# A change to a kernel

A Trainium2 kernel in raw Bass. Each change is traced through the code before it is run; then its result is given, and at the end why.

## The inputs

From the reference program:

~~~python
D_MODEL = 1024
BATCH = 1
SEQ = 256
DEPTH = 2
N_MEM = 256
HEAD_DIM = 64
SWA_HEADS = 8
SWA_KV_HEADS = 2
SWA_GROUP = SWA_HEADS // SWA_KV_HEADS
WINDOW = 128
SB_HEADS = 8
SB_BLOCK = 128
HGRN_HEAD_DIM = 128
HGRN_HEADS = D_MODEL // HGRN_HEAD_DIM
HGRN_CHUNK = 32
XA_HEADS = 4
XA_HEAD_DIM = D_MODEL // XA_HEADS
D_FF = 128 * ((8 * D_MODEL // 3 + 127) // 128)
CONV_WIDTH = 3
ROPE_THETA = 10000.0
EPS = 1e-6
N_EVEN = (DEPTH + 1) // 2
N_ODD = DEPTH // 2
SWA_Q_W = SWA_HEADS * HEAD_DIM
SWA_KV_W = SWA_KV_HEADS * HEAD_DIM
SB_W = SB_HEADS * HEAD_DIM
AB_IN = SWA_Q_W + 2 * SWA_KV_W + 3 * SB_W
AB_OUT = SWA_Q_W + SB_W
N_MIXERS = 2
POOL_WINDOWS = (2, 4, 8, 16)
POOL_GROUPS = len(POOL_WINDOWS)
POOL_GROUP_DIM = D_MODEL // POOL_GROUPS
N_HEADS = 16
N_KV_GROUPS = 4
HEADS_PER_GROUP = N_HEADS // N_KV_GROUPS
HEAD_DIM_2 = D_MODEL // N_HEADS
Q_DIM = N_HEADS * HEAD_DIM_2
KV_DIM = N_KV_GROUPS * HEAD_DIM_2
N_BRANCHES = 3
CMP_STRIDE = 16
CMP_BLOCK = 2 * CMP_STRIDE
def setup_inputs(seed=0):
    out = dict(first_inputs(seed))
    for name, value in second_inputs(seed + 1).items():
        if name != "x":
            out[name + "_2"] = value
    return out
def setup_inputs(seed=0):
    import zlib
    import numpy as np
    out = dict(_drawn_inputs(seed))
    spreads = {}
    factors = {'norm_cross': 8.0,
     'norm_mem': 5.31,
     'swa_q_norm': 5.954,
     'swa_k_norm': 7.579,
     'hgrn_o_norm': 3.441,
     'xa_q_norm': 8.0,
     'xa_k_norm': 7.681,
     'nsa_pe_k_2': 23.017,
     'nsa_pe_v_2': 3.737,
     'swa_sinks': 8.0}
    for name, (base, spread) in spreads.items():
        noise = np.random.default_rng([zlib.crc32(name.encode()), seed]).standard_normal(out[name].shape)
        drawn = base * np.exp(spread * noise) if base else spread * noise
        out[name] = __import__('jax').numpy.asarray(drawn.astype(out[name].dtype))
    for name, factor in factors.items():
        out[name] = (out[name] * factor).astype(out[name].dtype)
    return out
~~~

## The kernel

This version passes the check below. Parts that the changes do not touch are left out, as marked.

~~~python
from contextlib import ExitStack
import concourse.bass as bass
import numpy as np
from concourse import mybir
F32 = mybir.dt.float32
F32R = mybir.dt.float32r
I32 = mybir.dt.int32
U32 = mybir.dt.uint32
ALU = mybir.AluOpType
ACT = mybir.ActivationFunctionType
AX = mybir.AxisListType.X
P = 128
T = 256
D = 1024
NB = D // P
BLK = T
SLOT = 16 * P
QUARTERS = 4
BANKS = 3
RAWS = 6
DEPTH = 4
FF = 22
MOE_FF = 28
EXPERTS = 8
HALF = MOE_FF // 2
ALPHA = 4.0 ** 0.25
NCMP = 15
# ... lines 28 to 41 left out
    for layer in range(2):
# ... lines 43 to 61 left out
PHASES, PER_EXPERT, SLOTS = plan()
# ... lines 63 to 66 left out
CONST = {}
# ... lines 68 to 84 left out
def build(nc, stream, x_in, mem_in, pos_in, params, consts, stage_consts, w1_in, out):
    ctx = ExitStack()
    with ctx:
# ... lines 88 to 90 left out
        def sb(name, cols, dt=F32):
            at = used[0]
            used[0] = at + (cols * 4 + 31) // 32 * 32
            t = nc.alloc_sbuf_tensor_at(name, [P, cols], dt, offset=at)
            placed[name] = at
            return t
        def over(name, first, cols, dt=F32, skip=0):
            return nc.alloc_sbuf_tensor_at(name, [P, cols], dt, offset=placed[first] + skip * 4)
        def sem(name):
            return ctx.enter_context(nc.semaphore(name))
        raw = [sb(f"raw{i}", SLOT) for i in range(RAWS)]
        wlo = [over(f"wlo{i}", f"raw{i}", SLOT, F32R) for i in range(RAWS)]
        whi = [sb(f"whi{i}", SLOT, F32R) for i in range(DEPTH)]
# ... lines 104 to 111 stand in the diff
        par = sb("par", N_PARAM)
        stage = sb("stage", 1024)
        zero = sb("zero", P, F32R)
        small = sb("small", 640)
        idx = sb("idx", 16, U32)
        few = sb("few", 1, I32)
        work = sb("work", 52 * BLK)
        probs_t = over("probs_t", "ahi", 2048)
        hg_values = over("hg_values", "ahi", 2048)
        hg_d0 = over("hg_d0", "ahi", 2048, skip=2048)
        hg_d1 = over("hg_d1", "ahi", 2048, skip=4096)
        mask_r = over("mask_r", "stage", 512, F32R)
        few_r = over("few_r", "work", 12288, F32R)
        ident_r = over("ident_r", "const", P, F32R)
        rope_tmp = over("rope_tmp", "alo", 4 * BLK)
        sb_z = over("sb_z", "alo", 3072)
        sb_t = over("sb_t", "ahi", 1536, skip=2048)
        ps = ctx.enter_context(nc.psum_tensor("ps", [P, 8, 512], F32))
        assert used[0] <= nc.sbuf_base, (used[0], nc.sbuf_base)
        def C(name, a=0, n=None):
            at, size = CONST[name]
            return const[:, at + a:at + (size if n is None else a + n)]
        def R(name, a=0, n=1):
            return par[:, PARAM[name][0] + a:PARAM[name][0] + a + n]
        def W(block, n=1):
            return work[:, block * BLK:(block + n) * BLK]
        def Wc(col, n):
            return work[:, col:col + n]
# ... lines 140 to 143 left out
        def r3(ap, b):
            return ap.rearrange("p (b c) -> p b c", b=b)
        raw_loaded = [sem(f"raw_loaded{i}") for i in range(RAWS)]
        hi_ready = sem("hi_ready")
        lo_ready = [sem(f"lo_ready{i}") for i in range(RAWS)]
        slot_used = sem("slot_used")
        banks_drained = sem("banks_drained")
        gate_act = sem("gate_act")
        act_ready = sem("act_ready")
# ... lines 153 to 174 left out
        rstd_ready = sem("rstd_ready")
# ... lines 176 to 180 left out
        h_ready = sem("h_ready")
# ... lines 182 to 305 left out
        SWA_U, XA_U, NSA_U = 0, (4, 6), 8
# ... lines 307 to 315 left out
        CMP_LANE = 66
        CMP_COLS = (20 * BLK, 24 * BLK)
# ... lines 318 to 353 left out
        def xa_bank(pair):
            return 4 + 2 * pair
        def mem_hi(c):
            return alo[:, c * BLK:(c + 1) * BLK]
        def mem_lo(c):
            return alo[:, (8 + c) * BLK:(9 + c) * BLK] if c < 6 else ahi[:, (2 + c) * BLK:(3 + c) * BLK]
# ... lines 360 to 369 left out
        def breaking_drained(u):
            return 2 * u + 2
        def o_bank(kind, o):
# ... lines 373 to 379 stand in the diff
            return (g % BANKS, (g + 1) % BANKS) if pair == 0 else ((g + 2) % BANKS, 3)
        def value_source(g):
            for name, (source, step) in VALUE_SOURCES.items():
# ... lines 383 to 389 left out
        def source_of(g):
# ... lines 391 to 395 left out
            for layer in range(2):
                s = g - PHASES[f"kv{layer}"].g
# ... lines 398 to 405 left out
        def wait_lo(eng, g, e=0):
            eng.wait_ge(lo_ready[g % RAWS], e * (PER_EXPERT // RAWS) + (g // RAWS + 1))
# ... lines 408 to 411 left out
        def _(sp):
# ... lines 413 to 419 left out
            sp.dma_start(Wc(10752, 256).bitcast(I32), pos_in).then_inc(positions_loaded, 16)
            for k in range(2, RAWS):
                sp.dma_start(raw[k][:, :], stream[source_of(k)]).then_inc(raw_loaded[k], 16)
            def load(g, source):
                sp.wait_ge(slot_used, g + (1 - RAWS))
                sp.dma_start(raw[g % RAWS][:, :], stream[source]).then_inc(raw_loaded[g % RAWS], 16)
# ... lines 426 to 428 left out
            def load_values(g, source, step, half):
                sp.wait_ge(slot_used, g + (1 - RAWS))
                two = stream[source:source + 2 * step].rearrange("(two s) p (b h x) -> p b two s h x", s=step, b=2, h=2)[:, :, :, 0, half]
                sp.dma_start(raw[g % RAWS][:, :].rearrange("p (b two x) -> p b two x", two=2, b=2), two).then_inc(raw_loaded[g % RAWS], 16)
# ... lines 433 to 438 left out
            with sp.Fori(0, EXPERTS) as e:
                for g in range(FIRST, FIRST + PER_EXPERT):
                    sp.wait_ge(slot_used, e * PER_EXPERT + (g + 1 - RAWS))
                    at, half = expert_slot(g)
                    to = raw[g % RAWS]
                    if half is None:
                        sp.dma_start(to[:, :], stream[e * PER_EXPERT + at]).then_inc(raw_loaded[g % RAWS], 16)
                    else:
                        two = stream[bass.ds(e * PER_EXPERT + at, 2)].rearrange("two p (b h x) -> p b two h x", b=2, h=2)
                        sp.dma_start(to[:, :].rearrange("p (b two x) -> p b two x", b=2, two=2), two[:, :, :, half]).then_inc(
# ... lines 449 to 456 left out
        def _(pool):
            def split_lo(g, e=0, odd=0):
                pool.wait_ge(hi_ready, e * PER_EXPERT + (g + 1))
                nc.gpsimd.tensor_tensor(wlo[g % RAWS][:, :], raw[g % RAWS][:, :], whi[hi_at(g, odd)][:, :].bitcast(F32),
                                        ALU.subtract).then_inc(lo_ready[g % RAWS], 1)
# ... lines 462 to 474 left out
        def _(act):
            chain = [0]
            def link(ins):
                chain[0] += 1
                ins.then_inc(act_step, 1)
                act.wait_ge(act_step, chain[0])
            def split_hi(g, e=0, odd=0):
                act.wait_ge(raw_loaded[g % RAWS], e * (16 * PER_EXPERT // RAWS) + 16 * (g // RAWS + 1))
                if g >= DEPTH:
                    act.wait_ge(slot_used, e * PER_EXPERT + (g - DEPTH + 1))
                nc.scalar.activation(whi[hi_at(g, odd)][:, :], raw[g % RAWS][:, :], ACT.Copy).then_inc(hi_ready, 1)
# ... lines 486 to 493 left out
            def norm_act(n, count, eps):
                act.wait_ge(sums_ready, n + 1)
                link(nc.scalar.activation(rstd[:, :], ps[:, 7, 0:BLK], ACT.Ln, scale=1.0 / count, bias=eps_ap(eps)))
                nc.scalar.activation(rstd[:, :], rstd[:, :], ACT.Exp, scale=-0.5).then_inc(rstd_ready, 1)
            def round_quarter(c, src):
                nc.scalar.activation(hh[:, c * 512:(c + 1) * 512], src[:, c * 512:(c + 1) * 512], ACT.Copy).then_inc(hi_done, 1)
# ... lines 500 to 539 left out
            def softmax_act(kind, u0, between=None):
                if between is not None:
                    between[-1]()
                us = units(kind)
                for step in range(len(us) + 2):
# ... lines 545 to 547 left out
                    if step >= 2:
                        u = u0 + step - 2
                        nk = P * key_tiles(kind, us[step - 2][1])
                        act.wait_ge(pt_ready, u + 1)
                        at_least(act, pv_done, u - 1)
                        nc.scalar.activation(r3(PT[u % 2], 4)[:, :, 0:nk], r3(banks(2), 4)[:, :, 0:nk], ACT.Copy).then_inc(pt_copied, 1)
                    if between is not None and step in between:
# ... lines 555 to 561 stand in the diff
                        for s in range(ph.n):
                            if before_last is not None and i == 3 and s == ph.n - 1:
                                before_last()
# ... lines 565 to 584 stand in the diff
                act.dma_start(W(24, 8), mem_in).then_inc(mem_loaded, 16)
                def mem_squares():
                    act.wait_ge(mem_loaded, 16 * (layer + 1))
# ... lines 588 to 591 left out
                def key_squares():
                    act.wait_ge(banks_drained, kv.e + 4)
# ... lines 594 to 599 left out
                def keep_last_values():
                    act.wait_ge(slot_used, kv.g + 12)
                    act.wait_ge(banks_drained, kv.e + 10)
                    nc.scalar.activation(W(26, 2), ps[:, value_banks(f"kv{layer}", 1)[0], :], ACT.Copy).then_inc(banks_drained, 1)
                def keep_turned(pair):
                    u = u0 + pair
                    act.wait_ge(pt_ready, u + 1)
                    nc.scalar.activation(PT[u % 2], banks(xa_bank(pair)), ACT.Copy).then_inc(pt_copied, 1)
# ... lines 608 to 664 left out
            xa_act(0, "ab_out")
            rms_act(3)
            def hg_input():
# ... lines 668 to 674 stand in the diff
            act.wait_ge(hg_lb, 1)
            nc.scalar.activation(small[:, 416:432], small[:, 400:416], ACT.Exp).then_inc(hg_lb_exp, 1)
            hg = PHASES["hg_in"]
# ... lines 678 to 699 left out
            for s in range(hg.n):
                if s in (9, 11):
                    pair = s // 2 - 4
                    act.wait_ge(slot_used, hg.g + s + 1)
# ... lines 704 to 719 left out
                if s == 9:
                    act.wait_ge(hg_s, 3)
                    nc.scalar.activation(HG_A[:, :, 1, :], r3(banks(4), 8), ACT.Copy).then_inc(hg_a, 1)
# ... lines 723 to 725 left out
            nc.scalar.activation(W(24, 8), W(24, 8), ACT.Silu).then_inc(hg_gate, 1)
# ... lines 727 to 752 left out
            out_rstd(3)
            out_round(2)
            out_round(3)
# ... lines 756 to 762 stand in the diff
                                     ACT.Copy).then_inc(pool_first, 1)
            for g in range(QUARTERS):
                act.wait_ge(pool_mixed, g + 1)
                round_quarter(g, hf)
                nc.scalar.activation(x[:, g * 512:(g + 1) * 512], x[:, g * 512:(g + 1) * 512], ACT.Copy, scale=ALPHA).then_inc(pool_scaled, 1)
            split_phase("pool")
# ... lines 769 to 775 stand in the diff
                nc.scalar.activation(small[:, 64:160], ps[:, 7, 0:96], ACT.Sigmoid).then_inc(gates_ready, 1)
            def cmp_hidden_silu():
                act.wait_ge(cmp_bias, 1)
                hidden = [ps[:, 7, 128 + 128 * br:192 + 128 * br].rearrange("p (g n) -> p g n", g=4)[:, :, 0:NCMP] for br in range(2)]
                nc.scalar.activation(small[:, 160:220].rearrange("p (g n) -> p g n", g=4), hidden[0], ACT.Silu, bias=small[:, 280:281])
                nc.scalar.activation(CMP_V.rearrange("p (g n) -> p g n", g=4)[:, :, 0:NCMP], hidden[1], ACT.Silu,
# ... lines 782 to 798 left out
            def few_keep_hi(e, q):
                act.wait_ge(few_turned, e * HALF + (q + 1))
                nc.scalar.activation(few_act(ahi, q), ps[:, 7, 0:2 * P], ACT.Copy).then_inc(few_act_hi, 1)
            def few_keep_y(e):
                act.wait_ge(slot_used, e * PER_EXPERT + (FIRST + PER_EXPERT))
# ... lines 804 to 808 left out
            def few_expert(e):
                for part in range(2):
                    gu, down = PHASES[f"moe_gu{part}"], PHASES[f"moe_down{part}"]
                    for s in range(gu.n):
# ... lines 813 to 816 left out
                        if s % 2:
                            act.wait_ge(slot_used, e * PER_EXPERT + (gu.g + s + 1))
                            act.wait_ge(few_tok, e * HALF + (q + 1))
                            nc.scalar.activation(few_gate(q), ps[:, q % 2, 0:2 * P], ACT.Silu).then_inc(gate_act, 1)
# ... lines 821 to 836 left out
            with act.Else():
                def expert(e, odd):
                    for part in range(2):
                        gu, down = PHASES[f"moe_gu{part}"], PHASES[f"moe_down{part}"]
                        for s in range(gu.n):
                            bank = pair_bank(part * HALF + s)
                            act.wait_ge(slot_used, e * PER_EXPERT + (gu.g + (s | 1) + 1))
                            act.wait_ge(act_ready, e * (2 * HALF) + (gu.a + s - 2))
                            nc.scalar.activation(Wc(512 * ((part * HALF + s) % 4), BLK), ps[:, bank, 0:BLK], ACT.Silu).then_inc(gate_act, 1)
# ... lines 846 to 852 left out
        def _(pe):
# ... lines 854 to 862 left out
            def keep_warm(bank, n):
                for _ in range(n):
                    mm(ps[:, bank, 0:BLK], zero[:, :], zero[:, :].unsqueeze(1).to_broadcast([P, 2, P]), start=True, stop=True)
            def proj_slot(ph, s, e=0, h=None, odd=0, idle=0, norm=None, first=0, src=None):
                g, bank = ph.g + s, (ph.g + s) % BANKS
                hi, lo = whi[hi_at(g, odd)], wlo[g % RAWS]
                wait_lo(pe, g, e)
                if ph.e + s > 2:
                    pe.wait_ge(banks_drained, e * (2 * HALF) + (ph.e + s - 2))
                if norm is not None:
                    keep_warm(bank, 6)
                    pe.wait_ge(rstd_ready, norm + 1)
                keep_warm(bank, idle)
                waits = h is not None and s == first
                by_rows = [(b, c) for b in range(2) for c in range(NB)]
                for b, c in sorted(by_rows, key=lambda bc: bc[1]) if waits else by_rows:
                    if waits and b == 0 and c % 2 == 0:
                        pe.wait_ge(h_ready, QUARTERS * (h - 1) + c // 2 + 1)
                    w = slice((b * NB + c) * P, (b * NB + c + 1) * P)
                    x_hi, x_lo = (t[:, c * BLK:(c + 1) * BLK] for t in (hh, hl)) if src is None else src(c)
# ... lines 883 to 888 stand in the diff
                hi, lo = whi[hi_at(g)], wlo[g % RAWS]
                wait_lo(pe, g)
                if half == 0:
                    pe.wait_ge(banks_drained, ph.e + s - (2 if pair else 1))
                by_in = lambda t, c: t[:, :].rearrange("p (b two c n) -> p c b two n", b=2, two=2, c=NB // 2)[:, c]
                for tt in range(2):
                    to = ps[:, value_banks(name, pair)[tt], :].rearrange("p (two b n) -> p b two n", two=2, b=2)
                    for c in range(NB // 2):
                        n = half * (NB // 2) + c
                        x_hi, x_lo = (t[:, n * BLK:(n + 1) * BLK] for t in (hh, hl)) if src is None else src(n)
                        tokens = slice(tt * P, (tt + 1) * P)
                        last = split_x(to, x_hi[:, tokens], x_lo[:, tokens], by_in(hi, c), by_in(lo, c),
                                       start=half == 0 and c == 0, stop=half == 1 and c == NB // 2 - 1)
                last.then_inc(slot_used, 1)
            def proj_pe(name, h, then=None, idle=0, norm=None):
# ... lines 904 to 911 left out
            def down_slot(ph, s, a0, e=0, odd=0):
                g = ph.g + s
                hi, lo = whi[hi_at(g, odd)], wlo[g % RAWS]
                wait_lo(pe, g, e)
                for c in range(2):
                    m = slice((2 * s + c) * BLK, (2 * s + c + 1) * BLK)
                    pe.wait_ge(act_ready, e * (2 * HALF) + (a0 + 2 * s + c + 1))
                    for b in range(NB):
                        w = slice((c * NB + b) * P, (c * NB + b + 1) * P)
                        last = split_mm(ps[:, 3 + b // 2, (b % 2) * BLK:(b % 2 + 1) * BLK], hi[:, w], lo[:, w], ahi[:, m], alo[:, m],
                                        False, False, skip_group_check=True)
                last.then_inc(slot_used, 1)
            def down_last(ph, s, a0):
                g = ph.g + s
                hi, lo = whi[hi_at(g)], wlo[g % RAWS]
                wait_lo(pe, g)
                pe.wait_ge(act_ready, a0 + 2 * s + 2)
                for b in range(NB):
# ... lines 930 to 934 left out
                    if b % 2:
                        last.then_inc(acc_ready if b < NB - 1 else slot_used, 1)
            def acc_zero(start, stop):
                for b in range(4):
                    last = mm(ps[:, 3 + b, :], zero[:, :], zero[:, :].unsqueeze(1).to_broadcast([P, 4, P]), start=start, stop=stop,
                              skip_group_check=True)
                return last
            def sums_pe(src, bank, wait):
# ... lines 943 to 969 left out
            def layer_norm_pe(i, mean, idle):
                mean()
                keep_warm(7, idle)
                norm_pe(8 + i)
            def ffn_pe(layer, h, norm, idle):
                at_least(pe, acc_drained, QUARTERS * layer)
                for i in range(4):
                    ph = PHASES[f"ffn{layer}_{i}"]
# ... lines 978 to 984 stand in the diff
                            acc_zero(True, False)
                        for s in range(ph.n):
                            if i == 3 and s == ph.n - 1:
# ... lines 988 to 990 left out
            def turn(dst, src):
                return nc.tensor.transpose(dst, src, ident)
            def softmax_pe(kind, u0, o0, q_at, k_at, v_at, cmp=None, between=None):
                us = units(kind)
                branches = 2 if kind == "nsa" else 1
                for step in range(len(us) + 4):
# ... lines 997 to 1027 left out
                    if step >= 4:
# ... lines 1029 to 1045 left out
                        for h in range(4):
                            at = 2 * place(kind, h)
                            for kt in range(kts):
                                last = mm(out_at(h), v_at(g, h, kt, br), pt[:, (at + kt) * P:(at + kt + 1) * P],
                                          start=(h < 2 and kt == 0 and br == 0 and cmp is None), stop=(kt == kts - 1 and br == branches - 1),
                                          skip_group_check=True)
                        last.then_inc(pv_done, 1)
            def xa_pe(layer, h):
                kv, u0 = PHASES[f"kv{layer}"], XA_U[layer]
                mem = lambda c: (mem_hi(c), mem_lo(c))
# ... lines 1056 to 1060 left out
                def scores(pair):
                    pe.wait_ge(heads_ready, 2 + 2 * layer + pair)
# ... lines 1063 to 1068 left out
                def turn_probs(pair):
                    u = u0 + pair
                    pe.wait_ge(probs_ready, u + 1)
                    for n in range(8):
                        last = turn(ps[:, xa_bank(pair) + n // 4, (n % 4) * P:(n % 4 + 1) * P], PROBS[u % 3][:, n * P:(n + 1) * P])
                    last.then_inc(pt_ready, 1)
                def products(pair):
                    u = u0 + pair
                    pe.wait_ge(pt_copied, u + 1)
                    pe.wait_ge(banks_drained, kv.e + 10 + 2 * pair)
                    for hl_ in range(2):
                        for qt in range(2):
                            for eb in range(2):
                                b, n = 2 * hl_ + eb, 2 * (2 * hl_ + qt)
                                for kt in range(2):
                                    last = mm(ps[:, xa_bank(pair) + b // 2, (b % 2) * 256 + qt * P:(b % 2) * 256 + (qt + 1) * P],
                                              Wc(6144 + kt * 1024 + (2 * (2 * pair + hl_) + eb) * P, P),
# ... lines 1086 to 1097 stand in the diff
                        pe.wait_ge(key_squares_folded, layer + 1)
                        head_sums_of(W(32, 8), range(4), 4)
                    if s == 6:
# ... lines 1101 to 1124 left out
            def token_rstd():
                pe.wait_ge(rstd_ready, 1)
# ... lines 1127 to 1197 left out
            def hg_rstd_columns():
                pe.wait_ge(rstd_ready, 5)
# ... lines 1200 to 1258 left out
            hi, lo = whi[hi_at(ph.g)], wlo[ph.g % RAWS]
# ... lines 1260 to 1296 left out
            def hidden_layers():
# ... lines 1298 to 1300 left out
                for br in range(2):
                    for j in range(16):
                        at = CMP_COLS[br] + j % 8 * CMP_LANE + j // 8
# ... lines 1304 to 1315 left out
            def compressed_scores():
# ... lines 1317 to 1319 left out
                for qt in range(2):
                    for h in range(16):
                        g, rows = h // 4, slice(64 * (h % 2), 64 * (h % 2) + 64)
                        at = (qt * 8 + h // 2 % 2 * 4 + g) * NCMP
# ... lines 1324 to 1378 left out
            def few_gather(pair, r, bank):
                takes = few_r[:, FEW_TAKE + pair * 512:FEW_TAKE + (pair + 1) * 512].rearrange("p (e t n) -> p t e n", e=2, t=2)
                for c in range(4):
                    n = 4 * r + c
                    to = ps[:, bank + c // 2, (c % 2) * 256:(c % 2 + 1) * 256].rearrange("p (e n) -> p e n", e=2)
# ... lines 1384 to 1399 left out
            def few_gu(gu, s, e, q):
# ... lines 1401 to 1405 left out
                for c in range(NB // 2):
                    n = e % 2 * NB + s % 2 * 4 + c
                    at = slice(n * P, (n + 1) * P)
# ... lines 1409 to 1417 left out
            def few_down(down, s, e, q, opens, closes):
                g = down.g + s
                hi, lo = whi[hi_at(g, e % 2)], wlo[g % RAWS]
# ... lines 1421 to 1429 left out
            def few_spread(e, r, bank):
                give = few_r[:, FEW_GIVE + e * 256:FEW_GIVE + (e + 1) * 256]
                for c in range(4):
                    n = 4 * r + c
                    to = ps[:, bank + c // 2, (c % 2) * 256:(c % 2 + 1) * 256]
# ... lines 1435 to 1483 left out
            with pe.Else():
# ... lines 1485 to 1492 left out
                def many_gu(gu, s, e, odd, j):
                    g, k = gu.g + s, s % 2
                    hi, lo = whi[hi_at(g, odd)], wlo[g % RAWS]
                    wait_lo(pe, g, e)
                    if k == 0:
                        pe.wait_ge(banks_drained, e * (2 * HALF) + (gu.e + s - 2))
                        for i in range(2):
                            mm(ps[:, pair_bank(j + i), :], zero[:, :], zero[:, :].unsqueeze(1).to_broadcast([P, 4, P]), start=True, stop=False,
                               skip_group_check=True)
# ... lines 1502 to 1521 left out
        def _(dve):
            chain, order = [0], [dve_step]
            V = nc.vector
            def step(ins):
                chain[0] = chain[0] + 1
                ins.then_inc(order[0], 1)
            def sync():
                dve.wait_ge(order[0], chain[0])
            def link(ins):
                step(ins)
                sync()
# ... lines 1533 to 1536 left out
            def drain(ph, s, write):
                dve.wait_ge(slot_used, ph.g + s + 1)
                write((ph.g + s) % BANKS, s).then_inc(banks_drained, 1)
# ... lines 1540 to 1653 left out
            def maxima(kind, u, g, scores):
# ... lines 1655 to 1663 left out
                V.tensor_tensor(small[:, s0 + 8:s0 + 12], small[:, s0:s0 + 4], R("sinks", 4 * g, 4), ALU.add).then_inc(negmax_ready, 1)
            def normalise(kind, u, g, qt, br):
# ... lines 1666 to 1670 left out
                if kind == "nsa":
                    at = 64 + qt * 48 + g * 12
# ... lines 1673 to 1697 left out
            def sliding_kept(u):
# ... lines 1699 to 1702 left out
                if u % 2:
                    dve.wait_ge(o_drained, sliding_drained(u))
                    V.memset(small[:, 639:640], 0.0).then_inc(h_ready, 1 if u == 1 else 2)
                if u == 3:
                    dve.wait_ge(o_drained, breaking_drained(u))
                    V.memset(small[:, 638:639], 0.0).then_inc(h_ready, 1)
            def evacuate(blocks, col, outputs, width=P):
                b0, n = blocks
                view = lambda t: t[:, :].rearrange("p (b c) -> p b c", b=NB)[:, b0:b0 + n, col:col + width]
                src = outputs[:, 0:n * width].rearrange("p (b c) -> p b c", b=n)
                link(V.tensor_copy(view(hh), src))
                V.tensor_tensor(view(hl), src, view(hh).bitcast(F32), ALU.subtract).then_inc(o_drained, 1)
            def conv_ffn(layer, l, alpha, after=None):
                conv = l is not None
                for i in range(4):
# ... lines 1718 to 1722 left out
                    first = 0 if i == 0 else HALF
                    for s in range(ph.n):
                        bank = (ph.g + s) % BANKS
                        buf = Wc(512 * bank, 512)
                        f = Wc(1536 + 256 * bank, 256)
                        dve.wait_ge(slot_used, ph.g + s + 1)
                        if conv:
                            for b in range(2):
                                p0 = b * FF + first + s
                                step(V.tensor_scalar(buf[:, b * BLK:(b + 1) * BLK], ps[:, bank, b * BLK:(b + 1) * BLK],
                                                     R("conv_w", l * 132 + 88 + p0), R("conv_b", l * 44 + p0), ALU.mult, ALU.add))
                            sync()
                            for tap in (1, 2):
                                for b in range(2):
                                    p0 = b * FF + first + s
                                    o = buf[:, b * BLK + tap:(b + 1) * BLK]
                                    ins = V.scalar_tensor_tensor(out=o, in0=ps[:, bank, b * BLK:(b + 1) * BLK - tap],
                                                                 scalar=R("conv_w", l * 132 + (2 - tap) * 44 + p0), in1=o,
                                                                 op0=ALU.mult, op1=ALU.add)
# ... lines 1742 to 1745 left out
                            ins.then_inc(banks_drained, 1)
                            split_lo(ph.g + s + AHEAD)
                            dve.wait_ge(banks_drained, ph.e + s + 1)
# ... lines 1749 to 1758 stand in the diff
                        dve.wait_ge(acc_ready, (QUARTERS - 1) * layer + c + 1)
                    else:
                        dve.wait_ge(slot_used, ph.g + ph.n)
                    if after is not None and c == QUARTERS - 1:
                        after(0)
                    V.scalar_tensor_tensor(out=xs(c), in0=xs(c), scalar=alpha, in1=ps[:, 3 + c, :], op0=ALU.mult,
                                           op1=ALU.add).then_inc(acc_drained, 1)
                    if not conv and c in (1, 2):
# ... lines 1767 to 1771 left out
                if after is not None:
# ... lines 1773 to 1775 left out
            def split_act(s, f):
                at = slice(s * BLK, (s + 1) * BLK)
                link(V.tensor_copy(ahi[:, at], f))
                V.tensor_tensor(alo[:, at], f, ahi[:, at].bitcast(F32), ALU.subtract).then_inc(act_ready, 1)
            def xa(layer, before):
                mem, kv, u0 = W(24, 8), PHASES[f"kv{layer}"], XA_U[layer]
                out = PHASES[before]
                def mem_halves():
                    mem_to_hi = lambda c: step(V.tensor_copy(alo[:, c * 512:(c + 1) * 512], q4(mem, c)))
                    lo_at = lambda c: alo[:, 2048 + c * 512:2560 + c * 512] if c < 3 else ahi[:, 2048:2560]
                    mem_to_lo = lambda c: V.tensor_tensor(lo_at(c), q4(mem, c), alo[:, c * 512:(c + 1) * 512].bitcast(F32),
                                                          ALU.subtract).then_inc(h_ready, 1)
                    sync()
                    staged(mem_to_hi, mem_to_lo)
                def mem_norm():
                    dve.wait_ge(rstd_ready, layer * 4 + 2)
# ... lines 1792 to 1794 left out
                for s in range(out.n):
# ... lines 1796 to 1798 left out
                    drain(out, s, lambda bank, s: V.scalar_tensor_tensor(out=xs(s), in0=xs(s), scalar=1.0, in1=ps[:, bank, :],
                                                                         op0=ALU.mult, op1=ALU.add))
# ... lines 1801 to 1807 left out
                def scale_heads(heads, blk, gain, r, after):
                    dve.wait_ge(xa_rstd, 3 * layer + after)
                    for h in heads:
                        for c in range(2):
                            ins = V.scalar_tensor_tensor(out=W(blk + 2 * h + c), in0=W(blk + 2 * h + c), scalar=R(gain, 2 * layer + c),
                                                         in1=W(r + h), op0=ALU.mult, op1=ALU.mult)
# ... lines 1814 to 1820 stand in the diff
                for s in range(12):
                    if s == 8:
                        maxima("xa", u0, 0, r3(banks(xa_bank(0)), 4))
                    if s == 10:
                        maxima("xa", u0 + 1, 0, r3(banks(xa_bank(1)), 4))
                    split_lo(kv.g + s + AHEAD)
                    if s == 4:
                        dve.wait_ge(xa_key_squares, layer + 1)
                        heads = W(32, 8).rearrange("p (n b c) -> p n b c", n=4, b=2)
                        V.tensor_tensor(heads[:, :, 0], heads[:, :, 0], heads[:, :, 1], ALU.add).then_inc(key_squares_folded, 1)
# ... lines 1831 to 1849 left out
                    if 4 <= s < 8:
                        if s == 4:
                            dve.wait_ge(h_ready, QUARTERS * (4 + 6 * layer))
                        dve.wait_ge(banks_drained, kv.e + s + 1)
                        link(V.tensor_tensor(q4(hf, s - 4), W(16 + 2 * (s - 4), 2), W(16 + 2 * (s - 4), 2), ALU.mult))
                        fold_into(512 * (s - 4), 512 * (s - 4) + BLK, BLK).then_inc(xa_squares, 1)
                for pair in range(2):
                    dve.wait_ge(pv_done, u0 + pair + 1)
                    evacuate((4 * pair, 4), 0, banks(xa_bank(pair)), BLK)
                    dve.wait_ge(o_drained, XA_O[layer] + pair + 1)
                    V.memset(small[:, 638 + pair:639 + pair], 0.0).then_inc(h_ready, 2)
                proj_add(f"o{layer}", square=4 * layer + 3)
            def attention_whole(outputs):
                dve.wait_ge(o_drained, outputs)
                V.memset(small[:, 639:640], 0.0).then_inc(h_ready, QUARTERS)
# ... lines 1865 to 1962 left out
            b, q, key = W(8, 8), W(0, 8), W(32, 8)
# ... lines 1964 to 1999 left out
            def keep(k):
# ... lines 2001 to 2003 left out
                at = 0 if lv == "diag" else lv
# ... lines 2005 to 2252 left out
            with dve.If(few_flag(dve)):
# ... lines 2254 to 2268 left out
                def keep_gathered(pair, r):
                    dve.wait_ge(gathered_ps, 2 * pair + r + 1)
                    kept = [keep_x_hi(r, odd, 5) for odd in range(2)]
                    for odd in range(2):
                        lo = keep_x_lo(r, odd, 5, kept[odd])
# ... lines 2274 to 2282 left out
                for odd in range(2):
                    if odd == 0:
                        dve.wait_ge(gathered_ps, 1)
                    first = keep_x_hi(0, odd, 5)
# ... lines 2287 to 2397 left out
def _constants():
# ... lines 2399 to 2402 left out
    first = (i % 64) < 32
# ... lines 2404 to 2434 left out
    for layer in range(2):
# ... lines 2436 to 2480 left out
~~~

## The check

Each version is built for the chip and then run in the instruction-level simulator with its race detector on. The run must end, and the outputs must be finite and agree with the reference within bounds. A version can fail by a data race, a semaphore race, a deadlock, NaN or inf, wrong values, a read of memory that it has not written, or a refusal by the build. The simulator fills memory that was never written with NaN and refuses most reads of bytes that still belong to an earlier tile.

## Change 1, to the kernel above

~~~diff
--- before.py
+++ after.py
@@ -104,8 +104,10 @@
         x = sb("x", NB * BLK)
         hh = sb("hh", NB * BLK, F32R)
         hl = sb("hl", NB * BLK, F32R)
+        h_pair = over("h_pair", "hh", 2 * NB * BLK, F32R)
         ahi = sb("ahi", HALF * BLK, F32R)
         alo = sb("alo", HALF * BLK, F32R)
+        a_pair = over("a_pair", "ahi", 2 * HALF * BLK, F32R)
         hf = sb("hf", NB * BLK)
         rstd = sb("rstd", BLK)
         const = sb("const", N_CONST)
@@ -373,7 +375,16 @@
             return 4 + o % 2
         def hi_at(g, odd=0):
             return (g + odd * PER_EXPERT) % DEPTH
+        def kv_banks(s):
+            return (2, 3) if s % 2 == 0 else (0, 1)
+        def gu_banks(s):
+            return (0, 1) if s % 2 == 0 else (2, 7)
+        def both_parts(two):
+            a, b = two
+            return ps[:, a:b + 1:b - a, :].rearrange("p b (x t) -> p b t x", x=2)
         def value_banks(name, pair=0):
+            if name in ("kv0", "kv1"):
+                return kv_banks(pair)
             if name == "nsa_in":
                 return 2, (PHASES[name].g + 6) % BANKS
             g = PHASES[name].g + VALUES[name]
@@ -555,7 +566,7 @@
                         between[step]()
                 if kind != "swa":
                     load_log_exp()
-            def ffn_act(layer, conv, before_last=None):
+            def ffn_act(layer, before_last=None):
                 for i in range(4):
                     ph = PHASES[f"ffn{layer}_{i}"]
                     if ph.kind == "down":
@@ -565,20 +576,12 @@
                             split_hi(ph.g + s + DEPTH)
                         continue
                     for s in range(ph.n):
-                        if conv:
-                            gate = Wc(512 * ((ph.g + s) % BANKS), BLK)
-                            act.wait_ge(banks_drained, ph.e + s + 1)
-                            nc.scalar.activation(gate, gate, ACT.Silu).then_inc(gate_act, 1)
-                        else:
-                            silu_gate(ph, s)
+                        gate = Wc(512 * ((ph.g + s) % BANKS), BLK)
+                        act.wait_ge(banks_drained, ph.e + s + 1)
+                        nc.scalar.activation(gate, gate, ACT.Silu).then_inc(gate_act, 1)
                         split_hi(ph.g + s + DEPTH)
                     if i == 2:
                         load_log_exp()
-            def silu_gate(ph, s):
-                bank = (ph.g + s) % BANKS
-                act.wait_ge(slot_used, ph.g + s + 1)
-                act.wait_ge(act_ready, ph.a + s - 2)
-                nc.scalar.activation(Wc(512 * bank, BLK), ps[:, bank, 0:BLK], ACT.Silu).then_inc(gate_act, 1)
             def xa_act(layer, before):
                 u0, kv = XA_U[layer], PHASES[f"kv{layer}"]
                 act.wait_ge(h_ready, QUARTERS * (2 + 6 * layer))
@@ -668,7 +671,7 @@
                 for c in range(QUARTERS):
                     act.wait_ge(acc_drained, c + 1)
                     round_gained(c, 8)
-            ffn_act(0, True, hg_input)
+            ffn_act(0, hg_input)
             for c in range(QUARTERS):
                 x_squares(c)
             act.dma_start(stage[:, :], stage_consts[STAGE["hgrn"]]).then_inc(stage_loaded, 16)
@@ -756,7 +759,7 @@
             act.dma_start(stage[:, :], stage_consts[STAGE["pool"]]).then_inc(stage_loaded, 16)
             xa_act(1, "hg_out")
             rms_act(7)
-            ffn_act(1, True)
+            ffn_act(1)
             for g in range(QUARTERS):
                 act.wait_ge(acc_drained, QUARTERS + g + 1)
                 nc.scalar.activation(pool_sums(1)[:, 2 * g:2 * g + 2, POOL_PAD:POOL_PAD + 1], xb(2 * g, 2).rearrange("p (b t) -> p b t", b=2)[:, :, 0:1],
@@ -769,7 +772,7 @@
             layer_norm_act(0)
             act.dma_start(stage[:, :], stage_consts[STAGE["nsa"]]).then_inc(stage_loaded, 16)
             act.dma_start(Wc(8192, 4480), w1_in).then_inc(w1_loaded, 16)
-            ffn_act(2, False)
+            ffn_act(2)
             layer_norm_act(1)
             def branch_gates():
                 act.wait_ge(gates_ps, 1)
@@ -883,6 +886,32 @@
                     last = split_mm(ps[:, bank, b * BLK:(b + 1) * BLK], hi[:, w], lo[:, w], x_hi, x_lo,
                                     c == 0 and not (waits and b), c == NB - 1, skip_group_check=waits)
                 last.then_inc(slot_used, 1)
+            def h_both(c):
+                return h_pair[:, :].rearrange("p (two n t) -> p two n t", two=2, t=BLK)[:, :, c], 0
+            def mem_both(c):
+                if c < 6:
+                    return r3(a_pair[:, :], 2 * HALF)[:, HALF + c:HALF + c + NB + 1:NB, :], 0
+                return r3(a_pair[:, :], 2 * HALF)[:, 2 + c:HALF + c + 1:HALF - 2, :], 1
+            def pair_slot(ph, s, two, h=None, idle=0, norm=None, first=0, both=h_both):
+                g = ph.g + s
+                hi, lo = whi[hi_at(g)], wlo[g % RAWS]
+                wait_lo(pe, g)
+                pe.wait_ge(banks_drained, ph.e + s - 1)
+                if norm is not None:
+                    keep_warm(two[0], 6)
+                    pe.wait_ge(rstd_ready, norm + 1)
+                keep_warm(two[0], idle)
+                waits = h is not None and s == first
+                by_rows = [(b, c) for b in range(2) for c in range(NB)]
+                for b, c in sorted(by_rows, key=lambda bc: bc[1]) if waits else by_rows:
+                    if waits and b == 0 and c % 2 == 0:
+                        pe.wait_ge(h_ready, QUARTERS * (h - 1) + c // 2 + 1)
+                    w = slice((b * NB + c) * P, (b * NB + c + 1) * P)
+                    x_both, x_hi = both(c)
+                    to = ps[:, two[b], :].rearrange("p (x t) -> p x t", x=2)
+                    mm(to, hi[:, w], x_both, start=c == 0, stop=False, skip_group_check=True)
+                    last = mm(to[:, x_hi], lo[:, w], x_both[:, x_hi], start=False, stop=c == NB - 1, skip_group_check=True)
+                last.then_inc(slot_used, 1)
             def value_slot(name, s, src=None):
                 ph = PHASES[name]
                 g, (pair, half) = ph.g + s, divmod(s - VALUES[name], 2)
@@ -978,7 +1007,10 @@
                     if ph.kind == "gu":
                         for s in range(ph.n):
                             first = i == 0 and s == 0
-                            proj_slot(ph, s, h=h if i == 0 else None, idle=idle if first else 0, norm=norm if first else None)
+                            if layer == 2:
+                                pair_slot(ph, s, gu_banks(s), h=h if i == 0 else None, idle=idle if first else 0, norm=norm if first else None)
+                            else:
+                                proj_slot(ph, s, h=h if i == 0 else None, idle=idle if first else 0, norm=norm if first else None)
                         a0 = ph.a
                     else:
                         if i == 1:
@@ -1086,12 +1118,12 @@
                                               PT[u % 2][:, (n + kt) * P:(n + kt + 1) * P], start=(kt == 0), stop=(kt == 1))
                     last.then_inc(pv_done, 1)
                 for s in range(12):
-                    if 4 <= s < 8:
-                        proj_slot(kv, s, h=h + 1, first=4)
-                    elif s >= 8:
+                    if s >= 8:
                         value_slot(f"kv{layer}", s, src=mem)
+                    elif s >= 4:
+                        pair_slot(kv, s, kv_banks(s), h=h + 1, first=4)
                     else:
-                        proj_slot(kv, s, h=h, src=mem)
+                        pair_slot(kv, s, kv_banks(s), h=h, both=mem_both)
                     if s == 1:
                         folded_norm_pe(3 + 4 * layer)
                     if s == 4:
@@ -1749,10 +1781,11 @@
                             dve.wait_ge(gate_act, ph.a + s + 1)
                             link(V.tensor_tensor(f, buf[:, 0:BLK], buf[:, BLK:2 * BLK], ALU.mult))
                         else:
+                            V.tensor_reduce(r3(buf, 2), both_parts(gu_banks(s)), AX, ALU.add).then_inc(banks_drained, 1)
                             split_lo(ph.g + s + AHEAD)
+                            dve.wait_ge(banks_drained, ph.e + s + 1)
                             dve.wait_ge(gate_act, ph.a + s + 1)
-                            V.tensor_tensor(f, buf[:, 0:BLK], ps[:, bank, BLK:2 * BLK], ALU.mult).then_inc(banks_drained, 1)
-                            dve.wait_ge(banks_drained, ph.e + s + 1)
+                            link(V.tensor_tensor(f, buf[:, 0:BLK], buf[:, BLK:2 * BLK], ALU.mult))
                         split_act(s, f)
                 for c in range(QUARTERS):
                     if c < QUARTERS - 1:
@@ -1814,7 +1847,7 @@
                     return ins
                 def keep(s):
                     at = 2 * s if s < 4 else 16 + 2 * (s - 4)
-                    drain(kv, s, lambda bank, s: V.tensor_copy(W(at, 2), ps[:, bank, :]))
+                    drain(kv, s, lambda bank, s: V.tensor_reduce(r3(W(at, 2), 2), both_parts(kv_banks(s)), AX, ALU.add))
                 def keep_values(tt, pair):
                     drain(kv, 9 + 2 * pair, lambda bank, s: V.tensor_copy(W(24 + 4 * tt + 2 * pair, 2),
                                                                           ps[:, value_banks(f"kv{layer}", pair)[tt], :]))
~~~

### Trace

1. The diff, hunk by hunk.
- `h_pair` aliases `hh`+`hl` (4096 columns); `a_pair` aliases `ahi`+`alo` (7168 columns). No new space.
- `kv_banks` gives (2,3)/(0,1), `gu_banks` (0,1)/(2,7); `both_parts` is a strided two-bank view; `value_banks` for kv uses `kv_banks(pair)`.
- `ffn_act` loses `conv` and `silu_gate`: layer 2 runs Silu in place on `Wc(512*bank, BLK)` after `banks_drained`. The `act_ready` wait goes.
- Three call sites follow.
- `h_both`, `mem_both`, `pair_slot`: one bank per row block `b`, waiting `banks_drained >= ph.e+s-1`.
- `ffn_pe` layer 2 and `xa_pe` s<8 use `pair_slot`.
- The non-conv DVE branch and `keep(s)` reduce two banks into SBUF.

2. Do the views hit the right bytes? `hh` and `hl` are 8192 bytes each and adjacent, so `h_both(c)` gives blocks c of `hh` and `hl`, hi at index 0. `a_pair` has 28 blocks: `ahi` 0..13, `alo` 14..27. For c=0 the slice 14:23:8 gives 14 and 22, that is `alo` blocks 0 and 8, equal to `mem_hi(0)`, `mem_lo(0)`. For c=5: 19 and 27, `alo` 5 and 13. For c=6 the slice 8:21:12 gives 8 and 20: `ahi` block 8 (`mem_lo(6)`, 2+c) and `alo` block 6 (hi), index 1. For c=7: 9 and 21. All match. The writers include `round_quarter`, `low_quarter` and `mem_halves`, under the names `hh`, `hl`, `alo`, `ahi`, at the same addresses and dtype F32R; `pair_slot` reads them after its `h_ready` wait.

3. Accumulation. The first `mm` writes [P,2,256] = 512 fp32, one bank. The Trainium skill, PSUM — Partial Sum Buffer, states that a starting matmul clears the written-bits of its whole bank and then sets those it writes; here it writes all 512 columns. With the `waits` ordering the two b groups sit in different banks, so neither clears the other. For c=6,7 with `mem_both` the halves swap: half 0 receives hi·lo and half 1 hi·hi plus lo·hi. The reduce adds both halves, so the total holds hi·hi + hi·lo + lo·hi for every c.

4. The reduce. `both_parts((2,7))` slices 2:8:5, banks 2 and 7, a step of 2560 elements; the view is [P,2,256,2] reduced on the last axis into `r3(buf,2)` = [P,2,256]. One PSUM input, fp32 SBUF output, four dimensions: legal for VectorE. Block b=0 lands in `buf[:,0:BLK]` (gate), b=1 in the up half, as the later product expects.

5. kv bank reuse, e=`kv.e`. `drain` increments `banks_drained` once per slot, so slot s drained means e+s+1. `pair_slot` s waits e+s-1, slot s-2 drained, which used the same pair: s=2 waits e+1 (slot 0, banks 2,3); s=7 waits e+6 (slot 5, banks 0,1). Slot 0 waits e-1: all of `out` except its last slot, at g-1, on bank (kv.g-1)%3. Is that bank 2? The old `value_banks` at g=kv.g+8 gave pair 0 (g%3,(g+1)%3); that does not fix kv.g, and `plan()` is left out. The last `out` slot collides with banks (2,3) only if kv.g%3==0. Slot 1 waits e, which covers it for (0,1). This stays an open risk.

6. Value slots. s=8 (pair 0, banks 2,3) waits e+7: slot 6, on (2,3), drained. s=10 (pair 1, banks 0,1) waits e+8: slot 7, on (0,1), drained. `keep_values` and `keep_last_values` take banks from the same `value_banks`. The attention banks are 4..7 by `xa_bank`, and `head_sums_of(..., 4)` starts at 4, disjoint from 0..3. Bank 3 is new for s=0; its earlier PE use is drained before `out` begins by data flow through `h_ready`. After kv, phase `o` uses banks 0..2 behind `products`, which for pair 1 waits e+12, every value drain. Closed by `pe.wait_ge(banks_drained, kv.e + 10 + 2 * pair)`.

7. ffn2 semaphores. Per slot DVE increments `banks_drained` once, ACT `gate_act` once, as before. Order: PE slot s, DVE reduce after `slot_used >= g+s+1`, ACT Silu after e+s+1, DVE product after `gate_act`, `link`, `split_act`. `split_hi(g+s+DEPTH)` needs slot s used, already true. `split_lo(g+s+AHEAD)` precedes the gate wait, so it needs the `split_hi` that ACT issued at slot s+AHEAD-DEPTH; the conv branch prints the same order against the same ACT loop, which requires AHEAD<DEPTH, and then ACT slot s-1 needs only drain s-1. No cycle forms.

8. The removed `act.wait_ge(act_ready, ph.a+s-2)` protected `buf` from ACT's overwrite. The first writer is now DVE's reduce at s, reusing `buf` of s-3. DVE read it in the product of s-3, which is followed by `link`; ACT's Silu of s-3 was awaited through `gate_act`. `f` of s-3 was last read by the unsynced subtract in `split_act`; later links on DVE follow, the pattern of the conv branch. The entry at s=0 is covered by PE's `h_ready` waits before `slot_used`.

9. Bank 7 in ffn2. Odd slots write banks 2 and 7; the down accumulators are 3..6, disjoint. Bank 7 also serves norms: `norm_act` reads `ps[:, 7, 0:BLK]`, then signals `rstd_ready`. Before ffn2 comes `layer_norm_pe(0)`: `keep_warm(7, idle)`, `norm_pe(8)`. Slot 1 is the first writer of bank 7. It follows slot 0 on PE, which either waits `rstd_ready >= norm+1` or waits `h_ready` for all four quarters of the normalised input; either comes after the `link`ed Ln read of bank 7. The mean's bank is in left-out lines. After ffn2, the next norm follows the down phase, which waits `act_ready` for every gu slot, hence every reduce.

10. ffn2 bank parity across phases. Slot s waits e+s-1, slot s-2 of the same parity. At i=0, slot 0 on (0,1) leaves the last `pool` slot possibly undrained by count, but a layer norm lies between and `h_ready` follows it; the `keep_warm(two[0], ...)` writes come after `layer_norm_pe`, whose sums need the drained x. At i=2, slot 0 on (0,1) waits e-1; phase 0 has HALF=14 slots (`first = 0 if i == 0 else HALF`), its last, s=13, on (2,7), and the down phase waited `act_ready` for all of them.

11. Weighing. Views, accumulation, counts and the removed wait all close on printed lines. The riskiest new access is kv slot 0 writing bank 2 while the last `out` slot may be undrained; the line `pe.wait_ge(banks_drained, ph.e + s - 1)` closes it unless kv.g%3==0, and even/odd assignment starting at (2,3) fits a last `out` bank of 0 or 1. No fault is certain on the printed lines; a possible PSUM race ranks first among the remainder. The version is expected to pass.

Verdict before the run: it passes the check (chance of passing: 77 in 100).

### Result

The version read memory that it had not written, or went out of bounds.

~~~text
RuntimeError: Attempt to read data for sbuf tensor a_pair_71 (id: 29) accessed memory that's potentially conflicting with
  - alo_70 (line 94, 
~~~

## Trying a fix

The simulator refuses a read named `a_pair_71` because it conflicts with `alo_70`, allocated at line 94 inside `sb`; the message is cut after that line number. `mem_halves` writes the memory input's halves through `alo` and `ahi`. Then `pair_slot` reads the same bytes through `mem_both`, whose `a_pair` is a separate allocation made by `over`. For c = 0 it takes blocks 14 and 22 of `a_pair`, which are blocks 0 and 8 of `alo`. The added `a_pair = over(...)` line sets this off: equal addresses do not make the bytes belong to the reading tensor. `h_pair` has the same slip over `hh` and `hl`. A repair must give writer and reader one tensor. Mending the allocations covers the left-out writers too, and keeps every address and the single wide matmul.

~~~diff
--- before.py
+++ after.py
@@ -103,10 +103,10 @@
         whi = [sb(f"whi{i}", SLOT, F32R) for i in range(DEPTH)]
         x = sb("x", NB * BLK)
-        hh = sb("hh", NB * BLK, F32R)
-        hl = sb("hl", NB * BLK, F32R)
-        h_pair = over("h_pair", "hh", 2 * NB * BLK, F32R)
-        ahi = sb("ahi", HALF * BLK, F32R)
-        alo = sb("alo", HALF * BLK, F32R)
-        a_pair = over("a_pair", "ahi", 2 * HALF * BLK, F32R)
+        h_pair = sb("h_pair", 2 * NB * BLK, F32R)
+        hh, hl = h_pair[:, 0:NB * BLK], h_pair[:, NB * BLK:2 * NB * BLK]
+        placed.update(hh=placed["h_pair"], hl=placed["h_pair"] + NB * BLK * 4)
+        a_pair = sb("a_pair", 2 * HALF * BLK, F32R)
+        ahi, alo = a_pair[:, 0:HALF * BLK], a_pair[:, HALF * BLK:2 * HALF * BLK]
+        placed.update(ahi=placed["a_pair"], alo=placed["a_pair"] + HALF * BLK * 4)
         hf = sb("hf", NB * BLK)
         rstd = sb("rstd", BLK)
~~~

Writes through `hh`, `hl`, `ahi` and `alo` now belong to `h_pair` or `a_pair`, the names that `pair_slot` reads. Sizes, addresses and the `placed` entries for `probs_t`, `rope_tmp`, `sb_z` and the rest are unchanged, so the space total holds. The risks are a left-out line that needs a tensor handle rather than a view, ownership tracked more coarsely than by bytes, and a bank race so far hidden by this refusal. Passing is likelier than not. Chance of passing: 76 in 100.

The patched version passed the check.

The pass confirms that giving writer and reader one tensor removes the refusal, for `a_pair` and `h_pair` together; no run tested `h_pair` alone. Every address, wait and instruction stays the same, so the patch quiets the check rather than changing what the program does, and the patched version was not run on a chip. It gives up nothing of the change. Re-anchoring the printed overlays on `a_pair` by `skip` could replace the entries for `ahi` and `alo`; no printed `over` outside the change needs the `hh` and `hl` entries. Left-out lines may use these entries.

## Why change 1 failed

The rule that decides the case is the one that the check states and the message shows at work: the simulator refuses most reads of bytes that still belong to another tensor, here bytes read through `a_pair` and written through `alo`. Before the change, `proj_slot` read `mem_hi(c)` and `mem_lo(c)`, slices of the same `alo` and `ahi` that `mem_halves` writes. The older alias `wlo` is safe because `split_lo` writes under `wlo` before PE reads it.

By the code only the checker objects: `alo` starts 14336 bytes after `ahi`, the blocks match, and the `h_ready` wait is the one `proj_slot` used.

The trace in hindsight. Step 2 held the deciding fact and passed over it: "under the names `hh`, `hl`, `alo`, `ahi`, at the same addresses and dtype F32R". It took equal addresses and an `h_ready` wait as enough. The printed `over` calls `nc.alloc_sbuf_tensor_at` with a new name, and no printed line has `a_pair` or `h_pair` as a destination. Step 11's "Views, accumulation, counts and the removed wait all close on printed lines" is false for that reason, and so is its "No fault is certain on the printed lines".

Step 7's "requires AHEAD<DEPTH" is too strong for the gu slots of ffn2: the reduce increments `banks_drained` before `split_lo`, so AHEAD equal to DEPTH forms no cycle in that loop either. The risk left open in step 5, kv slot 0 on bank 2 behind `ph.e + s - 1`, is not touched by the patch, and the patched version passed with the race detector on.

To carry over. When a change adds a tensor with `over` to span existing buffers, find a write under the new name before its first read; if every writer uses the old names, the simulator refuses most such reads even though addresses and waits are right. Slices of one allocation keep a single name for writer and reader.
